# A change to a kernel

A Trainium2 kernel in Tile. Each change is traced through the code before it is run; then its result is given, and at the end why.

## The inputs

From the reference program:

~~~python
D_MODEL = 1024
BATCH = 1
SEQ = 1024
DEPTH = 1
D_MIX = D_MODEL
D_SGU = D_MIX // 2
SGU_GROUPS = 4
SGU_GROUP_DIM = D_SGU // SGU_GROUPS
CHUNK = 128
N_HEADS = 8
HEAD_DIM = (D_MIX - D_SGU) // N_HEADS
N_KV_HEADS = 2
GQA_GROUP = N_HEADS // N_KV_HEADS
ROT_DIM = HEAD_DIM // 4
ROPE_THETA = 500000.0
IDX_HEADS = 8
IDX_DIM = 64
TOPK_MAX = 256
Q_BLOCK = 128
D_FF = 4 * D_MODEL
EPS = 1e-6
COL_SIZES = (D_SGU, D_SGU,
             N_HEADS * HEAD_DIM,
             N_KV_HEADS * HEAD_DIM,
             N_KV_HEADS * HEAD_DIM,
             IDX_HEADS * IDX_DIM,
             IDX_DIM,
             IDX_HEADS)
D_IN = sum(COL_SIZES)
kernel_name = "hybrid_sgu_dsa_block"
_first_inputs = setup_inputs
_narrow_inputs = setup_inputs
~~~

The reference program's inputs, by name, type and shape:

~~~text
x: float32 [1, 1024, 1024]
c: float32 [1, 1024]
positions: int32 [1, 1024]
w_ada: float32 [1, 1024, 6144]
b_ada: float32 [1, 6144]
g_pre_mix: float32 [1, 1024]
w_in: float32 [1, 1024, 2376]
g_sgu_v: float32 [1, 512]
w_spatial: float32 [1, 4, 128, 128]
b_spatial: float32 [1, 4, 128]
g_out_sgu: float32 [1, 512]
g_out_attn: float32 [1, 512]
w_out: float32 [1, 1024, 1024]
g_post_mix: float32 [1, 1024]
g_pre_ffn: float32 [1, 1024]
w_ff1: float32 [1, 1024, 4096]
w_ff2: float32 [1, 4096, 1024]
g_post_ffn: float32 [1, 1024]
~~~

## The kernel

This version passes the check below.

~~~python
import math
from contextlib import ExitStack
import concourse.bass as bass
import concourse.tile as tile
from concourse import mybir
from concourse._compat import with_exitstack
from concourse.masks import make_identity
F32 = mybir.dt.float32
F32R = mybir.dt.float32r
BF = mybir.dt.bfloat16
I32 = mybir.dt.int32
AF = mybir.ActivationFunctionType
OP = mybir.AluOpType
PSUM = bass.MemoryType.PSUM
P = 128
S = 1024
D = 1024
NB = 8
KD = 8
DFF = 4096
EPS = 1e-6
TOPK = 256
NEG = -3.0e38
BIG = float(2.0 ** 100)
SGN = -2147483648
INV_FREQ = [float.fromhex(h) for h in (
    "0x1.0000000000000p+0", "0x1.8d275e0000000p-3", "0x1.3411900000000p-5", "0x1.ddee9c0000000p-8",
    "0x1.72ba440000000p-10", "0x1.1f91f00000000p-12", "0x1.be21880000000p-15", "0x1.5a0f4e0000000p-17")]
C_U, C_V, C_Q, C_K, C_VAL, C_QI, C_KI = 0, 512, 1024, 1536, 1664, 1792, 2304
@with_exitstack
def trunk(ctx, tc, x, c, positions, w_ada, b_ada, g_pre_mix, w_in, g_sgu_v, w_spatial, b_spatial,
          g_out_sgu, g_out_attn, w_out, g_post_mix, g_pre_ffn, w_ff1, w_ff2, g_post_ffn, out, dbg=None):
    nc = tc.nc
    V, A, G, T = nc.vector, nc.scalar, nc.gpsimd, nc.tensor
    x2d = x[0]
    out2d = out[0]
    w_ada, w_in, w_out, w1, w2, w_sp = w_ada[0], w_in[0], w_out[0], w_ff1[0], w_ff2[0], w_spatial[0]
    uid = [0]
    def nm(s):
        uid[0] += 1
        return f"{s}_{uid[0]}"
    def bcast_rows(src, n, parts=P):
        return bass.AP(tensor=src.tensor, offset=src.offset, ap=[[0, parts], [1, n]])
    def rows(src, r0, n):
        return bass.AP(tensor=src.tensor, offset=src.offset + r0 * P, ap=[[P, n], [1, P]])
    cst = ctx.enter_context(tc.tile_pool(name="cst", bufs=1))
    hm = ctx.enter_context(tc.tile_pool(name="hm", bufs=2))
    wp = ctx.enter_context(tc.tile_pool(name="wp", bufs=12))
    rp = ctx.enter_context(tc.tile_pool(name="rp", bufs=2))
    ps = ctx.enter_context(tc.tile_pool(name="ps", bufs=2, space=PSUM))
    def p_mm():
        return ps.tile([P, 512], F32, tag="mm", name=nm("mm"))
    def p_tr():
        return ps.tile([P, 512], F32, tag="tr", name=nm("tr"), bufs=3)
    def p_lg():
        return ps.tile([P, 512], F32, tag="lg", name=nm("lg"), bufs=3)
    def ct(shape, dt, name):
        return cst.tile(shape, dt, tag=name, name=name)
    def push(name, side="left"):
        st = ExitStack()
        return st, st.enter_context(tc.tile_pool(name=name, bufs=1, side=side, reuse_waits="tile"))
    def stage(n):
        tc.cur_priority = n * 100000
    def after(ins, prev):
        if prev is not None:
            tc.add_manual_dep(ins.ins, prev.ins.name,
                              mybir.DependencyInfo(mybir.DependencyClass.NoSync, mybir.DependencyReason.DATA),
                              reason="one activation table at a time")
    stage(1)
    ident = ct([P, P], F32, "ident")
    make_identity(nc, ident)
    ones = ct([P, 1], F32, "ones")
    V.memset(ones, 1.0)
    mhalf = ct([P, 8], F32, "mhalf")
    V.memset(mhalf, -0.5)
    def rstd_of(dst, ss, n):
        w = ss.shape[-1]
        V.tensor_scalar(dst, ss, 1.0 / n, EPS, op0=OP.mult, op1=OP.add)
        G.tensor_tensor(dst, dst, mhalf[:, :w], op=OP.pow)
    mid_stack, mid = push("mid")
    KS = mid.tile([P, 2, S], F32R, name="KS")
    VV = mid.tile([P, NB, 2, 64], F32, name="VV")
    boff = [P * (b * (b + 1) // 2) for b in range(NB)]
    soff = {b: boff[b] - boff[2] for b in range(2, NB)}
    o0_dram = nc.dram_tensor("o0_scratch", [S, 512], F32, kind="Internal").ap()
    ya_dram = nc.dram_tensor("ya_scratch", [S, 512], F32, kind="Internal").ap()
    b_stack, bp = push("bp", "right")
    BI = bp.tile([P, P * 36], BF, name="BI")
    k_stack, kp = push("kp", "right")
    KI = kp.tile([P, S], F32R, name="KI")
    t0_stack, t0 = push("t0")
    crow = t0.tile([8, P], F32, name="crow")
    nc.scalar.dma_start(crow, rows(c, 0, 8))
    NR = 92
    rtile = t0.tile([NR, P], F32, name="rtile")
    posr = t0.tile([8, P], I32, name="posr")
    XT = {}
    def load_x(j):
        XT[j] = wp.tile([P, D], F32, tag="w", name=nm("x"))
        nc.sync.dma_start(XT[j], x2d[j * P:(j + 1) * P, :])
    ADB = [hm.tile([P, KD, 1024], F32, tag="hm", name=nm("ada")) for _ in range(2)]
    def load_ada(g, ks):
        for k in ks:
            nc.sync.dma_start(ADB[k // 4][:, 2 * (k % 4) + g], w_ada[k * P:(k + 1) * P, g * 1024:(g + 1) * 1024])
    load_ada(0, range(3))
    nc.scalar.dma_start(posr, rows(positions, 0, 8))
    for r0, src, off, n in ((0, g_pre_mix, 0, 8), (8, b_ada, 0, 48), (56, g_pre_ffn, 0, 8), (64, g_out_sgu, 0, 4),
                            (68, g_out_attn, 0, 4), (72, b_spatial, 0, 4), (76, g_post_mix, 0, 8),
                            (84, g_post_ffn, 0, 8)):
        nc.scalar.dma_start(rtile[r0:r0 + n], rows(src, off, n))
    load_ada(0, range(3, KD))
    for i in range(4):
        load_x(i)
        load_ada(1, range(2 * i, 2 * i + 2))
    pc = p_tr()
    T.transpose(pc[:, :8], crow, ident[:8, :8])
    sig = ct([P, 8], F32, "sig")
    A.activation(sig, pc[:, :8], AF.Sigmoid)
    cact = ct([P, 8], F32, "cact")
    V.tensor_tensor(cact, pc[:, :8], sig, op=OP.mult)
    cols = ct([P, NR], F32, "cols")
    pcol = p_tr()
    T.transpose(pcol[:, :NR], rtile, ident[:NR, :NR])
    V.tensor_copy(cols, pcol[:, :NR])
    posf = t0.tile([8, P], F32, name="posf")
    V.tensor_copy(posf, posr)
    pp = p_tr()
    T.transpose(pp[:, :8], posf, ident[:8, :8])
    ang = t0.tile([P, 8, 8], F32, name="ang")
    for f in range(8):
        V.tensor_scalar(ang[:, :, f], pp[:, :8], INV_FREQ[f], None, op0=OP.mult)
    CS = ct([P, 2, 8, 16], F32, "CS")
    MAGIC = 1.5 * 2.0 ** 23
    c1, c2 = 6.28125, 2029.0 / 2.0 ** 20
    c3 = 2 * math.pi - c1 - c2
    for i, (turn, add) in enumerate(((0.25, math.pi / 2), (0.0, 0.0))):
        n_ = t0.tile([P, 64], F32, name=nm("n"))
        a_ = ang.rearrange("p a b -> p (a b)")
        V.tensor_scalar(n_, a_, 1.0 / (2 * math.pi), turn, op0=OP.mult, op1=OP.add)
        V.tensor_scalar(n_, n_, MAGIC, None, op0=OP.add)
        V.tensor_scalar(n_, n_, MAGIC, None, op0=OP.subtract)
        r_ = t0.tile([P, 64], F32, name=nm("r"))
        V.scalar_tensor_tensor(r_, n_, -c1, a_, op0=OP.mult, op1=OP.add)
        V.scalar_tensor_tensor(r_, n_, -c2, r_, op0=OP.mult, op1=OP.add)
        V.scalar_tensor_tensor(r_, n_, -c3, r_, op0=OP.mult, op1=OP.add)
        if add:
            V.tensor_scalar(r_, r_, add, None, op0=OP.add)
        V.tensor_scalar(r_, r_, 3.1415925, -3.1415925, op0=OP.min, op1=OP.max)
        r3 = r_.rearrange("p (a b) -> p a b", a=8)
        for w in range(2):
            A.activation(CS[:, i, :, w * 8:w * 8 + 8], r3, AF.Sin)
    accs = [t0.tile([P, 1024], F32, tag="adacc", name=nm("adacc"), bufs=2) for _ in range(2)]
    for g, acc in enumerate(accs):
        for k in range(KD):
            t = ADB[k // 4][:, 2 * (k % 4) + g]
            if k == 0:
                V.tensor_scalar(acc, t, cact[:, 0:1], None, op0=OP.mult)
            else:
                V.scalar_tensor_tensor(acc, t, cact[:, k:k + 1], acc, op0=OP.mult, op1=OP.add)
    def ada_cols(dst, accs):
        p = p_mm()
        n = 0
        for acc in accs:
            for e in range(acc.shape[-1] // P):
                T.matmul(p[:, n:n + 1], acc[:, e * P:(e + 1) * P], ones, start=True, stop=True)
                n += 1
        V.tensor_copy(dst, p[:, :n])
    mod1 = ct([P, 16], F32, "mod1")
    for g in range(2):
        ada_cols(mod1[:, g * 8:g * 8 + 8], (accs[g],))
    G1 = ct([P, 8], F32, "G1")
    SH1 = ct([P, 8], F32, "SH1")
    V.tensor_tensor(SH1, mod1[:, 0:8], cols[:, 8:16], op=OP.add)
    V.scalar_tensor_tensor(G1, mod1[:, 8:16], 1.0, cols[:, 16:24], op0=OP.add, op1=OP.add)
    V.tensor_tensor(G1, G1, cols[:, 0:8], op=OP.mult)
    def load_w(src, k0, parts, scale=None, nk=2, vec=False, tile_of=None):
        n = sum(q[2] for q in parts)
        r = rp.tile([P, nk, 512], F32, tag="raw", name=nm("raw"))
        for at, col, w in parts:
            nc.sync.dma_start(r[:, :, at:at + w],
                              src[k0 * P:(k0 + nk) * P, col:col + w].rearrange("(k p) n -> p k n", p=P))
        res = []
        for i in range(nk):
            t = tile_of(k0 + i) if tile_of else wp.tile([P, 2, 512], F32R, tag="w", name=nm("w"))
            split_w(t[:, 0, :n], t[:, 1, :n], r[:, i, :n], None if scale is None else scale[:, k0 + i:k0 + i + 1], vec)
            res.append(t)
        return res
    def split_w(hi, lo, r, scale, vec=False):
        if scale is None:
            if vec:
                V.tensor_copy(hi, r)
            else:
                A.activation(hi, r, AF.Copy)
            G.tensor_tensor(lo, r, hi.bitcast(F32), op=OP.subtract)
        else:
            A.activation(hi, r, AF.Copy, scale=scale)
            V.scalar_tensor_tensor(lo, r, scale, hi.bitcast(F32), op0=OP.mult, op1=OP.subtract)
    def w_chunk(src, parts, scale=None, vec=False, tile_of=None):
        res = []
        for k0 in range(0, KD, 2):
            res += load_w(src, k0, parts, scale, vec=vec, tile_of=tile_of)
        return res
    xT = [t0.tile([P, KD, 512], F32, tag="xT", name=nm("xT"), bufs=2) for _ in range(2)]
    hT = [hm.tile([P, 2, KD, 512], F32R, tag="hm", name=nm("hT")) for _ in range(2)]
    ssx = ct([P, 8], F32, "ssx")
    rsx = ct([P, 8], F32, "rsx")
    def pre_norm(j):
        if j not in XT:
            load_x(j)
        xt = XT[j]
        jk = t0.tile([P, 1024], BF, tag="jk", name=nm("jk"), bufs=1)
        A.activation(jk, xt, AF.Square, accum_out=ssx[:, j:j + 1])
        rstd_of(rsx[:, j:j + 1], ssx[:, j:j + 1], D)
        if j < 4:
            A.activation(xt, xt, AF.Copy, scale=rsx[:, j:j + 1])
        else:
            V.tensor_scalar(xt, xt, rsx[:, j:j + 1], None, op0=OP.mult)
        for half in range(2):
            p = p_tr()
            for i in range(4):
                k = half * 4 + i
                T.transpose(p[:, i * P:(i + 1) * P], xt[:, k * P:(k + 1) * P], ident)
            dst = xT[j // 4][:, half * 4:half * 4 + 4, (j % 4) * P:(j % 4 + 1) * P]
            if j < 4 or half == 0:
                A.activation(dst, p.rearrange("p (k t) -> p k t", k=4), AF.Copy)
            else:
                V.tensor_copy(dst, p.rearrange("p (k t) -> p k t", k=4))
    def modulate(hh):
        for k in range(KD):
            g, sh = G1[:, k:k + 1], SH1[:, k:k + 1]
            f = t0.tile([P, 512], F32, tag="hf", name=nm("hf"), bufs=2)
            V.tensor_scalar(f, xT[hh][:, k], g, sh, op0=OP.mult, op1=OP.add)
            hi = hT[hh][:, 0, k]
            A.activation(hi, xT[hh][:, k], AF.Identity, scale=g, bias=sh)
            (G if k % 4 == 3 else V).tensor_tensor(hT[hh][:, 1, k], f, hi.bitcast(F32), op=OP.subtract)
    def proj(p, j, wt, n):
        h, t = hT[j // 4], (j % 4) * P
        for k in range(KD):
            lh, ll = h[:, 0, k, t:t + P], h[:, 1, k, t:t + P]
            T.matmul(p[:, :n], lh, wt[k][:, 0, :n], start=k == 0, stop=False)
            T.matmul(p[:, :n], lh, wt[k][:, 1, :n], start=False, stop=False)
            T.matmul(p[:, :n], ll, wt[k][:, 0, :n], start=False, stop=k == KD - 1)
    def rope(t, j, nh, pool):
        q = t.rearrange("p (h e) -> p h e", h=nh)[:, :, 0:16]
        a = pool.tile([P, 8, 16], F32, tag="ropea", name=nm("ra"), bufs=1)[:, :nh]
        b = pool.tile([P, 8, 16], F32, tag="ropeb", name=nm("rb"), bufs=1)[:, :nh]
        cb = CS[:, 0, j, None, :].to_broadcast([P, nh, 16])
        sb = CS[:, 1, j, None, :].to_broadcast([P, nh, 16])
        G.tensor_tensor(a, q, cb, op=OP.mult)
        G.tensor_tensor(b, q, sb, op=OP.mult)
        G.tensor_tensor(q[:, :, 0:8], a[:, :, 0:8], b[:, :, 8:16], op=OP.subtract)
        G.tensor_tensor(q[:, :, 8:16], a[:, :, 8:16], b[:, :, 0:8], op=OP.add)
    def dup_T(p, t, heads):
        for i, h in enumerate(heads):
            T.transpose(p[:, i * P:(i + 1) * P], t[:, h].rearrange("p w e -> p (w e)"), ident)
    WI = ct([P, NB, 8], F32, "WI")
    wC1 = w_chunk(w_in, [(0, C_K, 128), (128, C_KI, 72), (200, C_VAL, 128)], vec=True)
    for j in range(NB):
        pre_norm(j)
    stage(2)
    modulate(0)
    for j in range(NB):
        if j == 2:
            modulate(1)
        p = p_mm()
        proj(p, j, wC1, 328)
        kv = t0.tile([P, 3, 2, 64], F32, tag="kv", name=nm("kv"), bufs=2)
        A.activation(kv, p[:, :192].rearrange("p (h e) -> p h e", h=3)[:, :, None, :].to_broadcast([P, 3, 2, 64]), AF.Copy)
        A.activation(WI[:, j], p[:, 192:200], AF.Copy, scale=float(8.0 ** -0.5) * 0.125)
        vv = p[:, 200:328].rearrange("p (h e) -> p h e", h=2)
        A.activation(VV[:, j], vv, AF.Copy)
        rope(kv.rearrange("p h w e -> p (h w e)"), j, 6, kp)
        pt = p_tr()
        dup_T(pt, kv, range(3))
        s = slice(j * P, (j + 1) * P)
        pt3 = pt[:, :384].rearrange("p (h t) -> p h t", h=3)
        A.activation(KS[:, :, s], pt3[:, 0:2], AF.Copy)
        A.activation(KI[:, s], pt3[:, 2], AF.Copy)
        V.tensor_tensor(KS[64:128, :, s], pt3[64:128, 0:2], KS[64:128, :, s].bitcast(F32), op=OP.subtract)
        V.tensor_tensor(KI[64:128, s], pt3[64:128, 2], KI[64:128, s].bitcast(F32), op=OP.subtract)
    def q_stack(pool, q, grp, qs):
        qd = pool.tile([P, 4, 2, 64], F32, tag="qd", name=nm("qd"), bufs=1)
        qv = q[:, grp * 256:grp * 256 + 256].rearrange("p (h e) -> p h e", h=4)
        G.tensor_copy(qd, qv[:, :, None, :].to_broadcast([P, 4, 2, 64]))
        pt = p_tr()
        dup_T(pt, qd, range(4))
        A.activation(qs[:, 0], pt, AF.Copy)
        V.tensor_tensor(qs[:, 1], pt, qs[:, 0].bitcast(F32), op=OP.subtract)
        return qs
    def chunks(n):
        m = -(-n // 512)
        return [(i * (n // m), n // m) for i in range(m)]
    t0_stack.close()
    sc_stack, scp = push("scp")
    SC = scp.tile([P, P * 33], F32, name="SC")
    u_stack, up = push("up")
    gvb = up.tile([P, 512], F32, name="gvb")
    nc.sync.dma_start(gvb, bcast_rows(g_sgu_v, 512))
    wsp = wp.tile([P, 4, P], F32, tag="w", name="wsp")
    nc.sync.dma_start(wsp, w_sp.rearrange("g t s -> t g s"))
    G.affine_select(out=wsp, in_=wsp, compare_op=OP.is_ge, fill=0.0, base=0, pattern=[[0, 4], [-1, P]],
                    channel_multiplier=1)
    WM = up.tile([P, 4, P], F32, name="WM")
    pw = p_tr()
    for g in range(4):
        T.transpose(pw[:, g * P:(g + 1) * P], wsp[:, g, :], ident)
    A.activation(WM.rearrange("p a b -> p (a b)"), pw, AF.Copy)
    G.memset(BI[:, :boff[2]], 0.0)
    for b in range(2):
        e = boff[b + 1]
        G.affine_select(out=BI[:, e - P:e], in_=BI[:, e - P:e], compare_op=OP.is_ge, fill=-BIG, base=0,
                        pattern=[[-1, P]], channel_multiplier=1)
    i_stack, ip = push("ip", "right")
    stage(3)
    wC0 = w_chunk(w_in, [(0, C_QI, 512)])
    QI = {}
    IB = (7, 6, 5, 4, 3, 2)
    def qi_proj(b):
        p = p_mm()
        proj(p, b, wC0, 512)
        QI[b] = ip.tile([P, 512], F32, tag="qi", name=nm("qi"), bufs=3)
        A.activation(QI[b], p, AF.Copy)
        rope(QI[b], b, 8, kp)
    def index(b):
        n = P * (b + 1)
        sc = SC[:, soff[b]:soff[b] + n]
        ch = chunks(n)
        for grp in range(2):
            qs = q_stack(ip, QI[b], grp, ip.tile([P, 2, 512], F32R, tag="qs", name=nm("qs"), bufs=2))
            for h4 in range(4):
                h = grp * 4 + h4
                r = ip.tile([P, 1024], F32, tag="relu", name=nm("relu"), bufs=2)
                for c0, w in ch:
                    pl = p_lg()
                    for q in range(2):
                        T.matmul(pl[:, :w], qs[:, q, h4 * P:(h4 + 1) * P], KI[:, c0:c0 + w], start=q == 0, stop=q == 1)
                    A.activation(r[:, c0:c0 + w], pl[:, :w], AF.Relu)
                if h == 0:
                    V.tensor_scalar(sc, r[:, :n], WI[:, b, h:h + 1], None, op0=OP.mult)
                else:
                    V.scalar_tensor_tensor(sc, r[:, :n], WI[:, b, h:h + 1], sc, op0=OP.mult, op1=OP.add)
        G.affine_select(out=sc[:, n - P:], in_=sc[:, n - P:], compare_op=OP.is_ge, fill=NEG, base=0,
                        pattern=[[-1, P]], channel_multiplier=1)
    for i, b in enumerate(IB):
        if i == 0:
            qi_proj(IB[0])
            qi_proj(IB[1])
            qi_proj(IB[2])
        elif i + 2 < len(IB):
            qi_proj(IB[i + 2])
        index(b)
    i_stack.close()
    k_stack.close()
    q_st, qp = push("qp", "right")
    p2_stack, p2 = push("p2", "right")
    mod2 = ct([P, 32], F32, "mod2")
    def ada_sum(g):
        acc = wp.tile([P, 1024], F32, tag="w", name=nm("adacc"))
        for k in range(KD):
            t = wp.tile([P, 1024], F32, tag="w", name=nm("ada"))
            nc.sync.dma_start(t, w_ada[k * P:(k + 1) * P, g * 1024:g * 1024 + 1024])
            if k == 0:
                V.tensor_scalar(acc, t, cact[:, 0:1], None, op0=OP.mult)
            else:
                V.scalar_tensor_tensor(acc, t, cact[:, k:k + 1], acc, op0=OP.mult, op1=OP.add)
        return acc
    G2 = ct([P, 8], F32, "G2")
    SH2 = ct([P, 8], F32, "SH2")
    gate = ct([P, 2, 8], F32, "gate")
    ADA = {}
    def ada_use(g):
        m = mod2[:, (g - 2) * 8:(g - 2) * 8 + 8]
        ada_cols(m, (ADA[g],))
        if g == 3:
            V.tensor_tensor(SH2, m, cols[:, 32:40], op=OP.add)
        elif g == 4:
            V.scalar_tensor_tensor(G2, m, 1.0, cols[:, 40:48], op0=OP.add, op1=OP.add)
            V.tensor_tensor(G2, G2, cols[:, 56:64], op=OP.mult)
        else:
            i, b0, g0 = (0, 24, 76) if g == 2 else (1, 48, 84)
            V.tensor_tensor(gate[:, i], m, cols[:, b0:b0 + 8], op=OP.add)
            V.tensor_tensor(gate[:, i], gate[:, i], cols[:, g0:g0 + 8], op=OP.mult)
    def gate_rows(dst, i):
        for hh in range(2):
            p = p_tr()
            for k in range(4):
                T.matmul(p[:, k * P:(k + 1) * P], gate[:, i, hh * 4 + k:hh * 4 + k + 1].to_broadcast([P, P]), ident,
                         start=True, stop=True)
            A.activation(dst[:, hh * 512:hh * 512 + 512], p, AF.Copy)
    stage(4)
    ssv = ct([P, NB, 4], F32, "ssv")
    ssa = ct([P, NB, 2], F32, "ssa")
    def gating(cc, j, p):
        uv = up.tile([P, 512], F32, tag="uv", name=nm("uv"), bufs=2)
        ge = A.activation(uv, p, AF.Gelu_apprx_tanh)
        vn = up.tile([P, 2, P], F32, tag="vn", name=nm("vn"), bufs=2)
        ss = ssv[:, j, 2 * cc:2 * cc + 2]
        for i in range(2):
            v = uv[:, 256 + i * P:256 + (i + 1) * P]
            V.tensor_tensor_reduce(vn[:, i], v, v, scale=1.0, scalar=0.0, op0=OP.mult, op1=OP.add,
                                   accum_out=ss[:, i:i + 1])
        rstd_of(ss, ss, P)
        G.tensor_tensor(vn.rearrange("p a b -> p (a b)"), uv[:, 256:], gvb[:, cc * 256:cc * 256 + 256], op=OP.mult)
        pg = p_mm()
        ya = up.tile([P, 2, P], F32, tag="ya", name=nm("ya"), bufs=2)
        for i in range(2):
            g = 2 * cc + i
            v = uv[:, 256 + i * P:256 + (i + 1) * P]
            G.tensor_scalar(vn[:, i], vn[:, i], ss[:, i:i + 1], None, op0=OP.mult)
            T.matmul(pg[:, i * P:(i + 1) * P], WM[:, g], vn[:, i], start=True, stop=True)
            V.scalar_tensor_tensor(ya[:, i], pg[:, i * P:(i + 1) * P], cols[:, 72 + g:73 + g],
                                   uv[:, i * P:(i + 1) * P], op0=OP.add, op1=OP.mult)
        A.activation(vn.rearrange("p a b -> p (a b)"), ya.rearrange("p a b -> p (a b)"), AF.Square,
                     accum_out=ssa[:, j, cc:cc + 1])
        nc.sync.dma_start(ya_dram[j * P:(j + 1) * P, 256 * cc:256 * cc + 256], ya.rearrange("p a b -> p (a b)"))
        return ge
    pend = []
    for cc in range(2):
        wt = w_chunk(w_in, [(0, C_U + 256 * cc, 256), (256, C_V + 256 * cc, 256)])
        for j in range(NB):
            p = p_mm()
            proj(p, j, wt, 512)
            pend.append((cc, j, p))
            if len(pend) > 1:
                gating(*pend.pop(0))
    last_gelu = gating(*pend.pop(0))
    wQ = w_chunk(w_in, [(0, C_Q, 512)])
    QT = {}
    OB = (0, 1, 7, 6, 5, 4, 3, 2)
    def q_proj(b):
        p = p_mm()
        proj(p, b, wQ, 512)
        QT[b] = qp.tile([P, 512], F32, tag="q", name=nm("q"), bufs=8)
        A.activation(QT[b], p, AF.Copy)
        rope(QT[b], b, 8, qp)
    for b in OB:
        q_proj(b)
    stage(5)
    def junk(b):
        return BI[:, boff[b]:boff[b] + P * (b + 1)]
    groups = [([6, 7], {6}), ([4, 5], {5}), ([2, 3], {3})]
    GT = []
    for gi, (bs, on_act) in enumerate(groups):
        n = len(bs)
        cnt = ct([P, n], F32, f"cnt{gi}")
        sg = ct([P, n], F32, f"sg{gi}")
        kk = ct([P, n], F32, f"kk{gi}")
        kd = ct([P, n], F32, f"kd{gi}")
        th = ct([P, n], I32, f"th{gi}")
        dd = ct([P, n], I32, f"dd{gi}")
        GT.append((cnt, sg, kk, kd, th, dd))
    def score(b):
        return SC[:, soff[b]:soff[b] + P * (b + 1)]
    def count_d(b, thr, dst):
        V.tensor_scalar(junk(b), score(b), thr, None, op0=OP.is_ge, op1=OP.add, accum_out=dst)
    def select(gi):
        bs, on_act = groups[gi]
        cnt, sg, kk, kd, th, dd = GT[gi]
        for i, b in enumerate(bs):
            n = P * (b + 1)
            count_d(b, 0.0, cnt[:, i:i + 1])
            V.tensor_scalar(sg[:, i:i + 1], cnt[:, i:i + 1], TOPK - 0.5, 2.0, op0=OP.is_ge, op1=OP.mult)
            V.tensor_scalar(sg[:, i:i + 1], sg[:, i:i + 1], 1.0, None, op0=OP.subtract)
            a = (2 * TOPK - 1 - n) / 2.0
            V.tensor_scalar(kd[:, i:i + 1], sg[:, i:i + 1], a, n - TOPK + 1 + a, op0=OP.mult, op1=OP.add)
            if b in on_act:
                V.tensor_scalar(kk[:, i:i + 1], kd[:, i:i + 1], 2.0, -n - 1.5, op0=OP.mult, op1=OP.add)
            else:
                V.tensor_copy(kk[:, i:i + 1], kd[:, i:i + 1])
            V.memset(th[:, i:i + 1], (1 << 30) | (SGN if b in on_act else 0))
            V.tensor_scalar(score(b), score(b), sg[:, i:i + 1], None, op0=OP.mult)
        for bit in range(30, -1, -1):
            for i, b in enumerate(bs):
                t = th[:, i:i + 1].bitcast(F32)
                if b in on_act:
                    A.activation(junk(b), score(b), AF.Sign, bias=t, scale=1.0, accum_out=cnt[:, i:i + 1])
                else:
                    count_d(b, t, cnt[:, i:i + 1])
            V.tensor_tensor(dd, cnt, kk, op=OP.is_lt)
            V.scalar_tensor_tensor(th, dd, bit, th, op0=OP.logical_shift_left, op1=OP.bitwise_xor)
            if bit:
                V.tensor_scalar(th, th, 1 << (bit - 1), None, op0=OP.bitwise_or)
        n = len(bs)
        lo = ct([P, n], I32, f"lo{gi}")
        hi = ct([P, n], I32, f"hi{gi}")
        cy = ct([P, n], I32, f"cy{gi}")
        V.tensor_scalar(th, th, 0x7FFFFFFF, None, op0=OP.bitwise_and)
        V.tensor_scalar(lo, th, 0xFFF, None, op0=OP.bitwise_and)
        V.tensor_scalar(hi, th, 12, None, op0=OP.logical_shift_right)
        V.tensor_scalar(cy, lo, 4095, None, op0=OP.is_equal)
        V.tensor_tensor(hi, hi, cy, op=OP.add)
        V.tensor_scalar(lo, lo, 1, None, op0=OP.add)
        V.tensor_scalar(lo, lo, 0xFFF, None, op0=OP.bitwise_and)
        V.scalar_tensor_tensor(hi, hi, 12, lo, op0=OP.logical_shift_left, op1=OP.bitwise_or)
        for i, b in enumerate(bs):
            if b not in on_act:
                continue
            s = slice(i, i + 1)
            count_d(b, hi[:, s].bitcast(F32), cnt[:, s])
            V.tensor_tensor(dd[:, s], cnt[:, s], kd[:, s], op=OP.is_ge)
            V.copy_predicated(th[:, s], dd[:, s], hi[:, s])
        tf = ct([P, n], F32, f"tf{gi}")
        V.tensor_tensor(tf, th.bitcast(F32), sg, op=OP.mult)
        for i, b in enumerate(bs):
            w = P * (b + 1)
            s = slice(i, i + 1)
            sc = score(b)
            V.tensor_scalar(sc, sc, sg[:, s], None, op0=OP.mult)
            lt = BI[:, boff[b]:boff[b] + w]
            eq = up.tile([P, 1024], BF, tag="uv", name=nm("eq"), bufs=2)[:, :w]
            V.tensor_scalar(lt, sc, tf[:, s], None, op0=OP.is_lt, op1=OP.add, accum_out=cnt[:, s])
            V.tensor_scalar(eq, sc, tf[:, s], BIG, op0=OP.is_equal, op1=OP.mult)
            V.tensor_tensor_scan(sc, eq, eq, 0.0, op0=OP.add, op1=OP.max)
            V.tensor_scalar(cnt[:, s], cnt[:, s], float(TOPK - w), BIG, op0=OP.add, op1=OP.mult)
            V.tensor_tensor(cnt[:, s], cnt[:, s], sc[:, w - 1:w], op=OP.add)
            V.scalar_tensor_tensor(eq, sc, cnt[:, s], eq, op0=OP.is_gt, op1=OP.mult)
            V.scalar_tensor_tensor(lt, lt, -BIG, eq, op0=OP.mult, op1=OP.subtract)
    tc.cur_priority = 250000
    select(0)
    tc.cur_priority = 350000
    select(1)
    tc.cur_priority = 360000
    select(2)
    u_stack.close()
    sc_stack.close()
    stage(6)
    o_stack, op_ = push("op")
    gout = cols[:, 64:72]
    sso = ct([P, NB, 2], F32, "sso")
    mT = {}
    rsa = ct([P, NB], F32, "rsa")
    ssb = ct([P, NB], F32, "ssb")
    rsb = ct([P, NB], F32, "rsb")
    mxs = ct([P, 2, NB, 8], F32, "mxs")
    sms = ct([P, NB, 8], F32, "sms")
    def merge_T(j, half, src):
        h, t = j // 4, (j % 4) * P
        if h not in mT:
            mT[h] = hm.tile([P, 2, KD, 512], F32R, tag="hm", name=nm("mT"))
        p = p_tr()
        for i in range(4):
            T.transpose(p[:, i * P:(i + 1) * P], src[:, i * P:(i + 1) * P], ident)
        p4 = p.rearrange("p (k t) -> p k t", k=4)
        hi = mT[h][:, 0, half * 4:half * 4 + 4, t:t + P]
        A.activation(hi, p4, AF.Copy)
        V.tensor_tensor(mT[h][:, 1, half * 4:half * 4 + 4, t:t + P], p4, hi.bitcast(F32), op=OP.subtract)
    units = [(b, grp, pair) for b in OB for grp in range(2) for pair in range(2)]
    QS, LT, YB, PO, FM = {}, {}, {}, {}, {}
    def logits(u):
        b, grp, pair = units[u]
        ch = chunks(P * (b + 1))
        bias = BI[:, boff[b]:boff[b] + P * (b + 1)]
        for h2 in range(2):
            h4 = pair * 2 + h2
            h = grp * 4 + h4
            L = wp.tile([P, 1024], F32, tag="w", name=nm("L"))[:, :P * (b + 1)]
            top = 3e38
            for i, (c0, cw) in enumerate(ch):
                pl = p_lg()[:, :cw]
                for q in range(2):
                    T.matmul(pl, QS[b, grp][:, q, h4 * P:(h4 + 1) * P], KS[:, grp, c0:c0 + cw], start=q == 0, stop=q == 1)
                V.tensor_tensor_reduce(L[:, c0:c0 + cw], pl, bias[:, c0:c0 + cw], scale=-0.125, scalar=top,
                                       op0=OP.add, op1=OP.min, accum_out=mxs[:, i, b, h:h + 1])
                top = mxs[:, i, b, h:h + 1]
            ex = A.activation(L, L, AF.Exp, scale=-1.0, bias=top, accum_out=sms[:, b, h:h + 1])
            after(ex, last_gelu)
            LT[u, h2] = L
    def values(u):
        b, grp, pair = units[u]
        ns = b + 1
        if pair == 0:
            PO[b, grp] = p_mm()
        po = PO[b, grp]
        for s0 in range(0, ns, 2):
            cnt_s = min(2, ns - s0)
            pt = probs_T(u, s0, cnt_s)
            e = p2.tile([P, 512], F32, tag="pT", name=nm("pT"), bufs=3)
            wd = cnt_s * 256
            A.activation(e[:, :wd], pt[:, :wd], AF.Copy)
            for si in range(cnt_s):
                for h2 in range(2):
                    o = (pair * 2 + h2) * 64
                    first = pair == 0 and s0 + si + h2 == 0
                    mm = T.matmul(po[:, o:o + 64], e[:, (si * 2 + h2) * P:(si * 2 + h2 + 1) * P], VV[:, s0 + si, grp],
                                  start=first, stop=pair == 1 and s0 + si == ns - 1 and h2 == 1)
                    if first:
                        FM[b, grp] = mm
                    else:
                        after(mm, FM[b, grp])
        if pair == 1:
            normed(yb_of(b)[:, grp * 256:grp * 256 + 256].rearrange("p (h e) -> p h e", h=4),
                   po[:, :256].rearrange("p (h e) -> p h e", h=4), b, grp * 4, 4)
    def probs_T(u, s0, cnt_s):
        pt = p_tr()
        for si in range(cnt_s):
            for h2 in range(2):
                T.transpose(pt[:, (si * 2 + h2) * P:(si * 2 + h2 + 1) * P],
                            LT[u, h2][:, (s0 + si) * P:(s0 + si + 1) * P], ident)
        return pt
    def yb_of(b):
        if b not in YB:
            YB[b] = p2.tile([P, 512], F32, tag="yb", name=nm("yb"), bufs=3)
        return YB[b]
    def normed(dst, src, b, h, n):
        V.reciprocal(sms[:, b, h:h + n], sms[:, b, h:h + n])
        V.tensor_tensor(dst, src, sms[:, b, h:h + n, None].to_broadcast([P, n, 64]), op=OP.mult)
    def finish(b):
        yb = YB[b]
        jb = p2.tile([P, 512], BF, tag="jb", name=nm("jb"), bufs=2)
        A.activation(jb, yb, AF.Square, accum_out=ssb[:, b:b + 1])
        rstd_of(rsb[:, b:b + 1], ssb[:, b:b + 1], 512)
        V.tensor_scalar(yb, yb, rsb[:, b:b + 1], None, op0=OP.mult)
        merge_T(b, 1, yb)
    def finish_a(b):
        ya = p2.tile([P, 512], F32, tag="yb", name=nm("ya"), bufs=3)
        nc.sync.dma_start(ya, ya_dram[b * P:(b + 1) * P, :])
        V.tensor_tensor(rsa[:, b:b + 1], ssa[:, b, 0:1], ssa[:, b, 1:2], op=OP.add)
        rstd_of(rsa[:, b:b + 1], rsa[:, b:b + 1], 512)
        V.tensor_scalar(ya, ya, rsa[:, b:b + 1], None, op0=OP.mult)
        merge_T(b, 0, ya)
    def stack_for(u):
        if u < len(units) and units[u][2] == 0:
            b, grp, _ = units[u]
            QS[b, grp] = q_stack(p2, QT[b], grp, wp.tile([P, 2, 512], F32R, tag="w", name=nm("qs")))
    def oproj(p, j, wt):
        h, t = mT[j // 4], (j % 4) * P
        for k in range(KD):
            lh, ll = h[:, 0, k, t:t + P], h[:, 1, k, t:t + P]
            T.matmul(p, lh, wt[k][:, 0], start=k == 0, stop=False)
            T.matmul(p, lh, wt[k][:, 1], start=False, stop=False)
            T.matmul(p, ll, wt[k][:, 0], start=False, stop=k == KD - 1)
    def oproj0(j):
        p = p_mm()
        oproj(p, j, WO[0])
        o0 = p2.tile([P, 512], F32, tag="yb", name=nm("o0"), bufs=3)
        A.activation(o0, p, AF.Copy)
        jk = p2.tile([P, 512], BF, tag="jb", name=nm("jk"), bufs=2)
        A.activation(jk, o0, AF.Square, accum_out=sso[:, j, 0:1])
        nc.sync.dma_start(o0_dram[j * P:(j + 1) * P, :], o0)
    WO = {}
    def wo_tile(k):
        if k < 6:
            return op_.tile([P, 2, 512], F32R, tag="wo", name=nm("wo"), bufs=6)
        return wp.tile([P, 2, 512], F32R, tag="w", name=nm("wo"))
    stack_for(0)
    logits(0)
    stack_for(2)
    for u, (b, grp, pair) in enumerate(units):
        if u + 1 < len(units):
            logits(u + 1)
        values(u)
        stack_for(u + 3)
        if u % 4 == 2:
            finish_a(b)
        if u in (20, 24, 28):
            ada_use(u // 4 - 3)
        if u in (16, 20, 24):
            ADA[u // 4 - 2] = ada_sum(u // 4 - 2)
        if u % 4 == 0 and u:
            finish(OB[u // 4 - 1])
        if u == 14:
            WO[0] = w_chunk(w_out, [(0, 0, 512)], gout, tile_of=wo_tile)
        if u >= 19 and u % 2:
            oproj0(OB[(u - 19) // 2])
    finish(OB[-1])
    oproj0(OB[-1])
    o_stack.close()
    p2_stack.close()
    q_st.close()
    b_stack.close()
    mid_stack.close()
    stage(8)
    late = ctx.enter_context(tc.tile_pool(name="late", bufs=1, reuse_waits="tile"))
    g2b = late.tile([P, D], F32, name="g2b")
    fa_stack, fa = push("fa")
    TT2 = fa.tile([P, 2, 4, 512], F32R, name="TT2")
    TT3 = fa.tile([P, 2, 4, 512], F32R, name="TT3")
    fc_stack, fc = push("fc")
    l2_stack, l2 = push("l2")
    g1b = l2.tile([P, D], F32, name="g1b")
    gate_rows(g1b, 0)
    def split(hi, lo, src, eng):
        A.activation(hi, src, AF.Copy)
        eng.tensor_tensor(lo, src, hi.bitcast(F32), op=OP.subtract)
    rso = ct([P, NB], F32, "rso")
    ss2 = ct([P, NB], F32, "ss2")
    rs2 = ct([P, NB], F32, "rs2")
    HB = {}
    def h2_block(j, y):
        t = (j % 4) * P
        hh = j // 4
        if hh not in HB:
            HB[hh] = hm.tile([P, 2, KD, 512], F32R, tag="hm", name=nm("hb"))
        f = l2.tile([P, KD, P], F32, tag="x1", name=nm("f"), bufs=3)
        for half in range(2):
            ks = slice(half * 4, half * 4 + 4)
            p = p_tr()
            for i in range(4):
                k = half * 4 + i
                T.transpose(p[:, i * P:(i + 1) * P], y[:, k * P:(k + 1) * P], ident)
            if half == 0:
                for i in range(4):
                    A.activation(f[:, i, :], p[:, i * P:(i + 1) * P], AF.Identity, scale=G2[:, i:i + 1],
                                 bias=SH2[:, i:i + 1])
            else:
                V.tensor_tensor(f[:, ks], p.rearrange("p (k t) -> p k t", k=4), G2[:, ks, None].to_broadcast([P, 4, P]),
                                op=OP.mult)
                G.tensor_tensor(f[:, ks], f[:, ks], SH2[:, ks, None].to_broadcast([P, 4, P]), op=OP.add)
        tk = slice(t, t + P)
        if hh == 0:
            for half in range(2):
                ks = slice(half * 4, half * 4 + 4)
                split(HB[0][:, 0, ks, tk], HB[0][:, 1, ks, tk], f[:, ks], V)
            return
        b11 = [HB[0][:, q, 0:4, tk].bitcast(F32) for q in range(2)]
        t1 = l2.tile([P, 4, P], F32, tag="t1", name=nm("t1"), bufs=1)
        V.tensor_tensor(t1, f[:, 0:4], b11[0], op=OP.subtract)
        V.tensor_tensor(t1, t1, b11[1], op=OP.subtract)
        split(HB[1][:, 0, 0:4, tk], HB[1][:, 1, 0:4, tk], t1, V)
        split(HB[1][:, 0, 4:8, tk], HB[1][:, 1, 4:8, tk], f[:, 4:8], V)
        G.tensor_tensor(f[:, 0:4], f[:, 4:8], f[:, 0:4], op=OP.subtract)
        split(TT3[:, 0, :, tk], TT3[:, 1, :, tk], f[:, 0:4], V)
        G.tensor_tensor(f[:, 0:4], f[:, 0:4], b11[0], op=OP.add)
        G.tensor_tensor(f[:, 0:4], f[:, 0:4], b11[1], op=OP.add)
        split(TT2[:, 0, :, tk], TT2[:, 1, :, tk], f[:, 0:4], V)
    wo = w_chunk(w_out, [(0, 512, 512)], gout)
    for j in range(NB):
        xt = l2.tile([P, D], F32, tag="x", name=nm("x"), bufs=2)
        nc.sync.dma_start(xt, x2d[j * P:(j + 1) * P, :])
        o0 = l2.tile([P, 512], F32, tag="o0", name=nm("o0"), bufs=2)
        nc.sync.dma_start(o0, o0_dram[j * P:(j + 1) * P, :])
        p = p_mm()
        oproj(p, j, wo)
        jk = l2.tile([P, 1024], BF, tag="jk", name=nm("jk"), bufs=1)
        A.activation(jk[:, 0:512], p, AF.Square, accum_out=sso[:, j, 1:2])
        V.tensor_tensor(rso[:, j:j + 1], sso[:, j, 0:1], sso[:, j, 1:2], op=OP.add)
        rstd_of(rso[:, j:j + 1], rso[:, j:j + 1], D)
        x1 = l2.tile([P, D], F32, tag="x1", name=nm("x1"), bufs=3)
        V.scalar_tensor_tensor(x1[:, 0:512], o0, rso[:, j:j + 1], g1b[:, 0:512], op0=OP.mult, op1=OP.mult)
        V.scalar_tensor_tensor(x1[:, 512:], p, rso[:, j:j + 1], g1b[:, 512:], op0=OP.mult, op1=OP.mult)
        V.tensor_tensor(x1, x1, xt, op=OP.add)
        nc.sync.dma_start(out2d[j * P:(j + 1) * P, :], x1)
        jk2 = l2.tile([P, 1024], BF, tag="jk", name=nm("jk2"), bufs=1)
        A.activation(jk2, x1, AF.Square, accum_out=ss2[:, j:j + 1])
        rstd_of(rs2[:, j:j + 1], ss2[:, j:j + 1], D)
        V.tensor_scalar(xt, x1, rs2[:, j:j + 1], None, op0=OP.mult)
        h2_block(j, xt)
    l2_stack.close()
    stage(9)
    fd_stack, fd = push("fd")
    TT4 = fd.tile([P, 2, 4, 512], F32R, name="TT4")
    NP = DFF // (2 * P)
    f_dram = [nc.dram_tensor(f"f_scratch{i}", [P, S], F32, kind="Internal").ap() for i in range(2 * NP)]
    BANK = (p_lg, p_tr, p_mm, p_lg, p_tr, p_mm, p_lg, p_tr)
    nbank = [0]
    def bank():
        nbank[0] += 1
        return BANK[(nbank[0] - 1) % 8]()
    B11, B21 = (HB[0][:, :, i * 4:i * 4 + 4] for i in range(2))
    T1, B22 = (HB[1][:, :, i * 4:i * 4 + 4] for i in range(2))
    def ctile():
        return fc.tile([P, 512], F32, tag="c", name=nm("c"), bufs=6)
    def wtile():
        return wp.tile([P, 2, 4, P], F32R, tag="w", name=nm("w"))
    def load_w1(pi):
        r = []
        for kh in range(2):
            t = rp.tile([P, 4, 2 * P], F32, tag="raw", name=nm("raw"))
            nc.sync.dma_start(t, w1[kh * 512:(kh + 1) * 512, pi * 2 * P:(pi + 1) * 2 * P].rearrange(
                "(k p) n -> p k n", p=P))
            r.append(t)
        return {(fi, kh): r[kh][:, :, fi * P:(fi + 1) * P] for fi in range(2) for kh in range(2)}
    def wsplit(src, eng):
        t = wtile()
        split(t[:, 0], t[:, 1], src, eng)
        return t
    def product(p, a, b, start=True, stop=True):
        for k in range(4):
            T.matmul(p, a[:, 0, k], b[:, 0, k], start=start and k == 0, stop=False)
            T.matmul(p, a[:, 0, k], b[:, 1, k], start=False, stop=False)
            T.matmul(p, a[:, 1, k], b[:, 0, k], start=False, stop=stop and k == 3)
    def store_f(f, pi, fi, th):
        ft = 2 * pi + fi
        nc.scalar.dma_start(f_dram[ft][:, th * 512:(th + 1) * 512], f)
    def relu2(f, src):
        V.scalar_tensor_tensor(f, src, 0.0, src, op0=OP.max, op1=OP.mult)
    NF = 2
    part, AW = {}, {}
    for pi in range(NF):
        raw = load_w1(pi)
        AW[pi] = {key: wsplit(raw[key], G) for key in raw}
        for fi in range(2):
            p = bank()
            product(p, AW[pi][fi, 0], B11)
            part[pi, fi] = ctile()
            A.activation(part[pi, fi], p, AF.Copy)
            p = bank()
            product(p, AW[pi][fi, 1], B21)
            f = ctile()
            V.tensor_tensor(f, part[pi, fi], p, op=OP.add)
            relu2(f, f)
            store_f(f, pi, fi, 0)
    for pi in range(NF):
        for fi in range(2):
            p = bank()
            product(p, AW[pi][fi, 0], T1, stop=False)
            product(p, AW[pi][fi, 1], B22, start=False)
            f = part[pi, fi]
            V.tensor_tensor(f, f, p, op=OP.add)
            relu2(f, f)
            store_f(f, pi, fi, 1)
    for k in range(4):
        t = fd.tile([P, 512], F32, tag="s", name=nm("t4"), bufs=4)
        G.tensor_tensor(t, TT2[:, 0, k].bitcast(F32), TT2[:, 1, k].bitcast(F32), op=OP.add)
        G.tensor_tensor(t, t, B21[:, 0, k].bitcast(F32), op=OP.subtract)
        G.tensor_tensor(t, t, B21[:, 1, k].bitcast(F32), op=OP.subtract)
        split(TT4[:, 0, k], TT4[:, 1, k], t, V)
    def dtile():
        return fd.tile([P, 512], F32, tag="d", name=nm("d"), bufs=5)
    def stile():
        return fd.tile([P, 4, P], F32, tag="s", name=nm("s"), bufs=4)
    for pi in range(NF, NP):
        if pi == 5:
            ADA[5] = ada_sum(5)
        if pi == 8:
            ada_use(5)
            gate_rows(g2b, 1)
        raw = load_w1(pi)
        a11, a12, a21, a22 = raw[0, 0], raw[0, 1], raw[1, 0], raw[1, 1]
        w11 = wsplit(a11, G)
        s1 = stile()
        G.tensor_tensor(s1, a21, a22, op=OP.add)
        ws1 = wsplit(s1, V)
        w12 = wsplit(a12, V)
        s2 = stile()
        G.tensor_tensor(s2, s1, a11, op=OP.subtract)
        s4 = stile()
        G.tensor_tensor(s4, a12, s2, op=OP.subtract)
        ws4 = wsplit(s4, V)
        ws2 = wsplit(s2, G)
        s3 = stile()
        V.tensor_tensor(s3, a11, a21, op=OP.subtract)
        ws3 = wsplit(s3, V)
        w22 = wsplit(a22, G)
        last = pi == NP - 1
        order = (6, 7, 4, 1, 5, 2, 3) if last else (1, 5, 6, 7, 4, 2, 3)
        AB = {1: (w11, B11), 5: (ws1, T1), 6: (ws2, TT2), 7: (ws3, TT3), 4: (w22, TT4), 2: (w12, B21), 3: (ws4, B22)}
        pp_ = {}
        for i in order:
            pp_[i] = bank()
            product(pp_[i], *AB[i])
        p1, p5, u2, u3 = ctile(), ctile(), ctile(), ctile()
        A.activation(p1, pp_[1], AF.Copy)
        A.activation(p5, pp_[5], AF.Copy)
        V.tensor_tensor(u2, p1, pp_[6], op=OP.add)
        V.tensor_tensor(u3, u2, pp_[7], op=OP.add)
        f21, f22, f11, f12 = dtile(), dtile(), dtile(), dtile()
        V.tensor_tensor(f21, u3, pp_[4], op=OP.subtract)
        relu2(f21, f21)
        store_f(f21, pi, 1, 0)
        G.tensor_tensor(f22, u3, p5, op=OP.add)
        relu2(f22, f22)
        store_f(f22, pi, 1, 1)
        V.tensor_tensor(f11, p1, pp_[2], op=OP.add)
        relu2(f11, f11)
        store_f(f11, pi, 0, 0)
        G.tensor_tensor(u2, u2, p5, op=OP.add)
        V.tensor_tensor(f12, u2, pp_[3], op=OP.add)
        relu2(f12, f12)
        store_f(f12, pi, 0, 1)
    fd_stack.close()
    fc_stack.close()
    fa_stack.close()
    stage(10)
    fb = ctx.enter_context(tc.tile_pool(name="fb", bufs=1, reuse_waits="tile"))
    CC = hm.tile([P, 2, 4, 2, 512], F32, tag="hm", name=nm("cc"))
    XX = hm.tile([P, 4, 4, 512], F32, tag="hm", name=nm("xx"))
    TO = {2: lambda t: CC[:, 0, t, 0], 3: lambda t: CC[:, 0, t, 1], 4: lambda t: CC[:, 1, t, 0],
          7: lambda t: CC[:, 1, t, 1], 1: lambda t: XX[:, 0, t], 5: lambda t: XX[:, 1, t], 6: lambda t: XX[:, 2, t]}
    ssf = ct([P, NB], F32, "ssf")
    rsf = ct([P, NB], F32, "rsf")
    def load_pair(pi):
        a, b = {}, {}
        for fi in range(2):
            ft = 2 * pi + fi
            rf = fb.tile([P, 2, 512], F32, tag="rf", name=nm("rf"), bufs=8)
            nc.sync.dma_start(rf, f_dram[ft].rearrange("p (t n) -> p t n", t=2))
            rw = fb.tile([P, 2, 512], F32, tag="rw", name=nm("rw"), bufs=8)
            nc.sync.dma_start(rw, w2[ft * P:(ft + 1) * P, :].rearrange("p (t n) -> p t n", t=2))
            for i in range(2):
                a[i, fi] = rf[:, i]
                b[fi, i] = rw[:, i]
        return a, b
    def stile2():
        return fb.tile([P, 512], F32, tag="s", name=nm("s"), bufs=5)
    def fsplit(src, eng):
        t = wp.tile([P, 2, 512], F32R, tag="w", name=nm("w"))
        split(t[:, 0], t[:, 1], src, eng)
        return t
    def combine(o, x, y, op, eng):
        eng.tensor_tensor(o, x, y, op=op)
        return o
    GP = 2
    pairs = list(range(NP - 1))
    groups2 = [pairs[i:i + GP] for i in range(0, len(pairs), GP)]
    for gi, prs in enumerate(groups2):
        L = {pr: load_pair(pr) for pr in prs}
        St = {}
        for i in (1, 2, 5, 6, 3, 7, 4):
            ops = {}
            for pr in prs:
                a, b = L[pr]
                if i == 1:
                    x, y = a[0, 0], b[0, 0]
                elif i == 2:
                    x, y = a[0, 1], b[1, 0]
                elif i == 5:
                    x = combine(stile2(), a[1, 0], a[1, 1], OP.add, G)
                    y = combine(stile2(), b[0, 1], b[0, 0], OP.subtract, G)
                elif i == 6:
                    x = combine(St[5, pr][0], St[5, pr][0], a[0, 0], OP.subtract, V)
                    y = combine(St[5, pr][1], b[1, 1], St[5, pr][1], OP.subtract, V)
                elif i == 3:
                    x = combine(a[0, 1], a[0, 1], St[6, pr][0], OP.subtract, G)
                    y = b[1, 1]
                elif i == 4:
                    x = a[1, 1]
                    y = combine(b[1, 0], St[6, pr][1], b[1, 0], OP.subtract, G)
                else:
                    x = combine(a[0, 0], a[0, 0], a[1, 0], OP.subtract, V)
                    y = combine(b[0, 1], b[1, 1], b[0, 1], OP.subtract, G)
                St[i, pr] = (x, y)
                ops[pr] = (fsplit(x, V), fsplit(y, G))
            for t in range(4):
                p = bank()
                n = 0
                for pr in prs:
                    x, y = ops[pr]
                    for qa, qb in ((0, 0), (0, 1), (1, 0)):
                        T.matmul(p, x[:, qa, t * P:(t + 1) * P], y[:, qb], start=n == 0, stop=n == 3 * len(prs) - 1)
                        n += 1
                o = TO[i](t)
                if gi == 0:
                    A.activation(o, p, AF.Copy)
                else:
                    V.tensor_tensor(o, o, p, op=OP.add)
    for t in range(4):
        e = (V, G)[t % 2]
        o = {i: TO[i](t) for i in TO}
        e.tensor_tensor(o[2], o[2], o[1], op=OP.add)
        e.tensor_tensor(o[6], o[6], o[1], op=OP.add)
        e.tensor_tensor(o[7], o[7], o[6], op=OP.add)
        e.tensor_tensor(o[4], o[7], o[4], op=OP.subtract)
        e.tensor_tensor(o[7], o[7], o[5], op=OP.add)
        e.tensor_tensor(o[3], o[3], o[6], op=OP.add)
        e.tensor_tensor(o[3], o[3], o[5], op=OP.add)
    a, b = load_pair(NP - 1)
    fa_ = {key: fsplit(a[key], V) for key in a}
    fb_ = {key: fsplit(b[key], G) for key in b}
    for j in range(NB):
        th, t = j // 4, j % 4
        acc = CC[:, th, t].rearrange("p c n -> p (c n)")
        x1 = wp.tile([P, D], F32, tag="w", name=nm("x1"))
        nc.sync.dma_start(x1, out2d[j * P:(j + 1) * P, :])
        for dh in range(2):
            p = bank()
            n = 0
            for fi in range(2):
                x, y = fa_[th, fi], fb_[fi, dh]
                for qa, qb in ((0, 0), (0, 1), (1, 0)):
                    T.matmul(p, x[:, qa, t * P:(t + 1) * P], y[:, qb], start=n == 0, stop=n == 5)
                    n += 1
            V.tensor_tensor(CC[:, th, t, dh], CC[:, th, t, dh], p, op=OP.add)
        jk = fb.tile([P, 1024], BF, tag="jk", name=nm("jk"), bufs=1)
        A.activation(jk, acc, AF.Square, accum_out=ssf[:, j:j + 1])
        rstd_of(rsf[:, j:j + 1], ssf[:, j:j + 1], D)
        V.scalar_tensor_tensor(acc, acc, rsf[:, j:j + 1], g2b, op0=OP.mult, op1=OP.mult)
        V.tensor_tensor(acc, acc, x1, op=OP.add)
        nc.sync.dma_start(out2d[j * P:(j + 1) * P, :], acc)
_INS = ["x", "c", "positions", "w_ada", "b_ada", "g_pre_mix", "w_in", "g_sgu_v", "w_spatial", "b_spatial",
        "g_out_sgu", "g_out_attn", "w_out", "g_post_mix", "g_pre_ffn", "w_ff1", "w_ff2", "g_post_ffn"]
_OUTS = [((1, 1024, 1024), "float32")]
def kernel(**inputs):
    import numpy as _np
    import concourse.bacc as _bacc
    import concourse.tile as _tile
    from concourse import mybir as _mybir
    from concourse.bass_utils import run_bass_kernel_spmd as _run
    nc = _bacc.Bacc("TRN2", target_bir_lowering=False, num_devices=1)
    arrays, args = {}, []
    for name in _INS:
        a = _np.ascontiguousarray(inputs[name])
        arrays[f"in_{name}_dram"] = a
        args.append(nc.dram_tensor(f"in_{name}_dram", a.shape, _mybir.dt.from_np(a.dtype), kind="ExternalInput").ap())
    for i, (shape, dtype) in enumerate(_OUTS):
        dt = _mybir.dt.from_np(_np.dtype(dtype))
        args.append(nc.dram_tensor(f"out_{i}_dram", shape, dt, kind="ExternalOutput").ap())
    with _tile.TileContext(nc, schedule_with_timeline_sim=True) as tc:
        trunk(tc, *args)
    r = _run(nc, [arrays], core_ids=[0])
    return r.results[0]["out_0_dram"]
~~~

## The check

Each version is built for the chip and then run in the instruction-level simulator with its race detector on. The run must end, and the outputs must be finite and agree with the reference within bounds. A version can fail by a data race, a semaphore race, a deadlock, NaN or inf, wrong values, a read of memory that it has not written, or a refusal by the build. The simulator fills memory that was never written with NaN and refuses most reads of bytes that still belong to an earlier tile. Tile gives a tile its slot at its first write; tiles of one tag take their slots in the order in which the code first writes them, while other ready work may be reordered; a deadlock over slots is found when the kernel is built.

## Change 1, to the kernel above

~~~diff
--- before.py
+++ after.py
@@ -670,7 +670,7 @@
     b_stack.close()
     mid_stack.close()
     stage(8)
-    late = ctx.enter_context(tc.tile_pool(name="late", bufs=1, reuse_waits="tile"))
+    late = ctx.enter_context(tc.tile_pool(name="late", bufs=1, side="left", reuse_waits="tile"))
     g2b = late.tile([P, D], F32, name="g2b")
     fa_stack, fa = push("fa")
     TT2 = fa.tile([P, 2, 4, 512], F32R, name="TT2")
@@ -872,7 +872,7 @@
     fc_stack.close()
     fa_stack.close()
     stage(10)
-    fb = ctx.enter_context(tc.tile_pool(name="fb", bufs=1, reuse_waits="tile"))
+    fb = ctx.enter_context(tc.tile_pool(name="fb", bufs=1, side="left", reuse_waits="tile"))
     CC = hm.tile([P, 2, 4, 2, 512], F32, tag="hm", name=nm("cc"))
     XX = hm.tile([P, 4, 4, 512], F32, tag="hm", name=nm("xx"))
     TO = {2: lambda t: CC[:, 0, t, 0], 3: lambda t: CC[:, 0, t, 1], 4: lambda t: CC[:, 1, t, 0],
@@ -883,16 +883,16 @@
         a, b = {}, {}
         for fi in range(2):
             ft = 2 * pi + fi
-            rf = fb.tile([P, 2, 512], F32, tag="rf", name=nm("rf"), bufs=8)
+            rf = fb.tile([P, 2, 512], F32, tag="r", name=nm("rf"), bufs=16)
             nc.sync.dma_start(rf, f_dram[ft].rearrange("p (t n) -> p t n", t=2))
-            rw = fb.tile([P, 2, 512], F32, tag="rw", name=nm("rw"), bufs=8)
+            rw = fb.tile([P, 2, 512], F32, tag="r", name=nm("rw"), bufs=16)
             nc.sync.dma_start(rw, w2[ft * P:(ft + 1) * P, :].rearrange("p (t n) -> p t n", t=2))
             for i in range(2):
                 a[i, fi] = rf[:, i]
                 b[fi, i] = rw[:, i]
         return a, b
     def stile2():
-        return fb.tile([P, 512], F32, tag="s", name=nm("s"), bufs=5)
+        return fb.tile([P, 512], F32, tag="s", name=nm("s"), bufs=2 * GP)
     def fsplit(src, eng):
         t = wp.tile([P, 2, 512], F32R, tag="w", name=nm("w"))
         split(t[:, 0], t[:, 1], src, eng)
@@ -900,7 +900,7 @@
     def combine(o, x, y, op, eng):
         eng.tensor_tensor(o, x, y, op=op)
         return o
-    GP = 2
+    GP = 3
     pairs = list(range(NP - 1))
     groups2 = [pairs[i:i + GP] for i in range(0, len(pairs), GP)]
     for gi, prs in enumerate(groups2):
~~~

### Trace

1. Hunks in order.
- `late` gains `side="left"`; it holds `g2b`, [128, 1024] F32.
- `fb` gains `side="left"`.
- `rf` and `rw`, formerly two tags of 8 slots, share tag `"r"` with `bufs=16`. Shapes are unchanged, 4 KiB per partition each.
- `stile2` goes from `bufs=5` to `bufs=2 * GP`, tag `"s"`, 2 KiB each.
- `GP` goes from 2 to 3, which regroups `groups2`.

2. Is `side="left"` a legal argument, and does it break the nesting of pools? `push` already calls `tc.tile_pool(name=name, bufs=1, side=side, reuse_waits="tile")` with `"left"` as its default. When `late` opens, `o_stack`, `p2_stack`, `q_st`, `b_stack` and `mid_stack` are closed. `fa`, `fc`, `l2` and `fd` nest above it on the left and close before `fb`. Closed.

3. Is `GP` bound when `stile2` reads it? `GP = 3` runs in the body of `trunk` before the loop that first calls `stile2`, so the closure finds 3 and `bufs` is 6 on every call.

4. Space in stage 10. `hm` 2 x 32768 = 65536; `wp` 12 x 4096 = 49152; `rp` 2 x 4096 = 8192; `late` 4096. `fb`: `r` 16 x 4096 = 65536, `s` 6 x 2048 = 12288, `jk` 2048, together 79872. Sum without `cst`: 206848.
The `cst` tiles add to 4228 bytes; rounding each up to 32 bytes gives 4992. The total is then 211840, against about 208 KiB usable by the Trainium skill's SBUF page. Margin is about 1,000 bytes.
Cross-check with an earlier stage: while `select` is built, `mid` 12288, `BI` 9216, `SC` 16896, `up` 12288, `qp` 19456 at most (`q` 16384, `qd` not from this pool) needs correction in the next step.

5. Correction: `q_stack` is called with `p2`, so `qp` holds `q` 16384 plus the two rope tiles 1024 = 17408. `p2` holds `qd` 2048, `pT` 6144, `yb` 6144, `jb` 2048 = 16384. With the base of 122880 that is 207360 before `cst`, already more than the new 206848. The space question closes on a layout whose pools coexist in the unchanged code.

6. Loops: `NP` = 16, `pairs` = 0..14, so five groups of three: [0,1,2], [3,4,5], ..., [12,13,14]. Pair 15 stays for the tail, `load_pair(NP - 1)`. No pair is dropped or repeated.
PSUM flags: `start=n == 0, stop=n == 3 * len(prs) - 1`; three pairs times three products give n = 0..8, stop at 8. Group 0 copies into `TO[i](t)`, groups 1 to 4 add.

7. Can the shared `"r"` tag wait for itself? Group 0 writes 12 tiles in slots 0..11. Group 1 writes 4 into the spare slots, and its other 8 need releases by group 0. Those come from `fsplit` and `combine` at steps up to i = 4 of group 0, none of which needs data from group 1. The middle group [6,7,8] repeats this. At the end, 4 tiles of pair 15 follow group [12,13,14]; all 16 fit at once. No cycle.

8. Do the `"s"` slots suffice? At i = 5 three pairs make x and y: six tiles for six slots. At i = 6 `combine(St[5, pr][0], St[5, pr][0], ...)` writes in place, without a new tile. Last readers are i = 3 (`St[6, pr][0]`) and i = 4 (`St[6, pr][1]`). The next request is i = 5 of the next group, after those in code order. With five slots three pairs would have stuck; six close it.

9. Does `wp` hold enough? Each i makes 3 x 2 = 6 split tiles, all read by every t. Twelve slots hold i and the next i. The third set waits for matmuls of the first, which need no later tile. The tail uses 8 splits and leaves 4 slots for `x1`.

10. In-place raw tiles: is anything overwritten before its last reader? `a[0, 1]` is split at i = 2, changed at i = 3; `a[0, 0]` is read at 1 and 6, changed at 7; `b[0, 1]` is read at 5, changed at 7; `b[1, 1]` is read at 6, 3, 7; `b[1, 0]` is read at 2, changed at 4. Tile orders each WAR. The three pairs own separate tiles through `L[pr]` and `St[i, pr]`, so none mixes with another.

11. PSUM tags stay at 2, 3 and 3 banks; one bank is taken per (i, t) and freed by the copy or add. Fewer partial sums pass through `V.tensor_tensor(o, o, p, op=OP.add)`, and the arithmetic is the same sum in another order.

12. Forecast: no fault found. The riskiest access is the first write of the sixth `"s"` tile at i = 5, which `bufs=2 * GP` closes with exactly six slots; the 2 KiB growth stays below the earlier peak. A pass is expected.

Verdict before the run: it passes the check (chance of passing: 93 in 100).

### Result

The version passed the check.

## Why change 1 passed

A near version deadlocked:

~~~text
DeadlockException: Deadlock detected!
Tile rf_1591_9043 (needed by I-9044, InstDMACopy from kernel.py::887) is waiting for a slot of tag 'r' of pool 'fb' (bufs=16); all of that tag's slots are held by rf_1499_8547, rf_1501_8551, rf_1503_8555, rf_1505_8559, rf_1507_8563, rf_1509_8567, rf_1587_9035, rf_1589_9039, rw_1500_8549, rw_1502_8553, rw_1504_8557, rw_1506_8561, rw_1508_8565, rw_1510_8569, rw_1588_9037, rw_1590_9041.
Tile s_1540_8717 (needed by I-8718, InstTensorTensor from kernel.py::901) is waiting for a slot of tag 's' of pool 'fb' (bufs=5); all of that tag's slots are held by s_1531_8695, s_1532_8697, s_1535_8705, s_1536_8707, s_1539_8715.
[cut]
~~~

From that version to this one:

~~~diff
--- before.py
+++ after.py
@@ -671,5 +671,5 @@
     mid_stack.close()
     stage(8)
-    late = ctx.enter_context(tc.tile_pool(name="late", bufs=1, reuse_waits="tile"))
+    late = ctx.enter_context(tc.tile_pool(name="late", bufs=1, side="left", reuse_waits="tile"))
     g2b = late.tile([P, D], F32, name="g2b")
     fa_stack, fa = push("fa")
@@ -873,5 +873,5 @@
     fa_stack.close()
     stage(10)
-    fb = ctx.enter_context(tc.tile_pool(name="fb", bufs=1, reuse_waits="tile"))
+    fb = ctx.enter_context(tc.tile_pool(name="fb", bufs=1, side="left", reuse_waits="tile"))
     CC = hm.tile([P, 2, 4, 2, 512], F32, tag="hm", name=nm("cc"))
     XX = hm.tile([P, 4, 4, 512], F32, tag="hm", name=nm("xx"))
@@ -893,5 +893,5 @@
         return a, b
     def stile2():
-        return fb.tile([P, 512], F32, tag="s", name=nm("s"), bufs=5)
+        return fb.tile([P, 512], F32, tag="s", name=nm("s"), bufs=2 * GP)
     def fsplit(src, eng):
         t = wp.tile([P, 2, 512], F32R, tag="w", name=nm("w"))
~~~

It could most easily have broken at `i == 5`. There every pair in `prs` takes two tiles from `stile2`, one for `x` and one for `y`; with `GP = 3` that is six tiles of tag `s`. At `i == 6` they are rewritten in place, so no slot comes free. Both are still needed: `St[6, pr][0]` at `i == 3` and `St[6, pr][1]` at `i == 4`. `bufs=2 * GP` gives exactly six slots.

The near version differs here only by `bufs=5`, and its message shows five `s` tiles held while `s_1540_8717` waits. That is the sixth tile, likely `y` of the third pair. The slots cannot return: the held tiles are also read by the `fsplit` calls of `i == 6`, whose `wp` tiles come after the sixth tile's own split in tag order. The rule is stated under "The check": tiles of one tag are first written in code order.

The wait on `rf_1591_9043` follows from that. Twelve raw tiles of one group and four of the next fill tag `r`'s sixteen slots, and the held group cannot finish. In this version it finishes and frees them. The two `side="left"` hunks do not bear on slots.

On a chip. No chip run of this version is shown, and a pass in the simulator leaves that open.

The trace in hindsight. The forecast was right. Step 8 decided it: six tiles, in-place rewriting, late last readers, and a correct statement that five slots would stick. The message bears this out, as it does step 7's count of twelve raw tiles plus four.

One false figure: step 4, "`qp` 19456 at most"; the value is 17408 (16384 for `q`, 1024 for the rope tiles), as step 5 itself corrects. The other sums recount: 4228 and 4992 for `cst`, 206848 for stage 10, 207360 for the earlier peak. The pass settles the space question and the legality of `side="left"`.

To carry over. When a group size grows, count the tiles each tag must hold at once over the whole group, up to the last reader of each, and compare with `bufs`; in-place reuse adds no tiles but keeps every slot held.
